# A change to a kernel

A Trainium2 kernel in Tile for eight cores. Each change is traced through the code before it is run; then its result is given, and at the end why.

## The inputs

From the reference program:

~~~python
D_MODEL = 1024
BATCH = 1
SEQ = 1024
DEPTH = 1
CHUNK = 64
Q_BLOCK = 128
HEAD_DIM = 64
MIX_WIDTH = D_MODEL
A_WIDTH = MIX_WIDTH // 2
B_WIDTH = MIX_WIDTH - A_WIDTH
A_HEADS = A_WIDTH // HEAD_DIM
B_HEADS = B_WIDTH // HEAD_DIM
KV_LATENT = 128
IDX_HEADS = 4
IDX_DIM = 32
TOPK_MAX = 256
NUM_BUCKETS = 32
MAX_DISTANCE = 128
ROPE_BASE = 10000.0
RMS_EPS = 1e-6
GN_EPS = 1e-5
FFN_HIDDEN = ((-(-(8 * D_MODEL) // 3) + 255) // 256) * 256
IN_SIZES = [A_WIDTH, KV_LATENT, IDX_HEADS * IDX_DIM, IDX_DIM, IDX_HEADS,
            B_WIDTH, B_WIDTH, B_WIDTH, B_WIDTH]
IN_WIDTH = sum(IN_SIZES)
IN_OFFSETS = [int(o) for o in np.cumsum(IN_SIZES)[:-1]]
kernel_name = "hybrid_dsa_retention_chunk_causal"
_drawn_inputs = setup_float32
def setup_float32(seed: int = 0) -> dict:
    key = jax.random.key(0)
    ks = jax.random.split(key, 20)
    f32 = jnp.float32
    def nrm(k, shape, fan_in):
        return jax.random.normal(k, shape, f32) * fan_in ** -0.5
    def gain(k, shape):
        return 1.0 + 0.02 * jax.random.normal(k, shape, f32)
    return {
        "x": jax.random.normal(ks[0], (BATCH, SEQ, D_MODEL), f32),
        "norm1_w": gain(ks[1], (DEPTH, D_MODEL)),
        "w_in": nrm(ks[2], (DEPTH, D_MODEL, IN_WIDTH), D_MODEL),
        "q_norm_w": gain(ks[3], (DEPTH, HEAD_DIM)),
        "k_norm_w": gain(ks[4], (DEPTH, HEAD_DIM)),
        "kv_norm_w": gain(ks[5], (DEPTH, KV_LATENT)),
        "w_uk": nrm(ks[6], (DEPTH, KV_LATENT, HEAD_DIM), KV_LATENT),
        "w_uv": nrm(ks[7], (DEPTH, KV_LATENT, HEAD_DIM), KV_LATENT),
        "rel_bias": 0.1 * jax.random.normal(ks[8], (NUM_BUCKETS, A_HEADS), f32),
        "ret_gn_w": gain(ks[9], (DEPTH, B_WIDTH)),
        "ret_gn_b": 0.02 * jax.random.normal(ks[10], (DEPTH, B_WIDTH), f32),
        "w_out": nrm(ks[11], (DEPTH, MIX_WIDTH, D_MODEL), MIX_WIDTH),
        "norm2_w": gain(ks[12], (DEPTH, D_MODEL)),
        "w_gate": nrm(ks[13], (DEPTH, D_MODEL, FFN_HIDDEN), D_MODEL),
        "w_up": nrm(ks[14], (DEPTH, D_MODEL, FFN_HIDDEN), D_MODEL),
        "w_down": nrm(ks[15], (DEPTH, FFN_HIDDEN, D_MODEL), FFN_HIDDEN),
    }
def setup_float32(seed=0):
    import zlib
    import numpy as np
    out = dict(_drawn_inputs(seed))
    spreads = {}
    factors = {'q_norm_w': 8.0,
     'k_norm_w': 8.0,
     'kv_norm_w': 8.0,
     'rel_bias': 8.0,
     'ret_gn_w': 31.586,
     'ret_gn_b': 29.857,
     'norm2_w': 13.065}
    for name, (base, spread) in spreads.items():
        noise = np.random.default_rng([zlib.crc32(name.encode()), seed]).standard_normal(out[name].shape)
        drawn = base * np.exp(spread * noise) if base else spread * noise
        out[name] = __import__('jax').numpy.asarray(drawn.astype(out[name].dtype))
    for name, factor in factors.items():
        out[name] = (out[name] * factor).astype(out[name].dtype)
    return out
def setup_inputs():
    return {k: jnp.asarray(v).astype(jnp.bfloat16) for k, v in setup_float32(0).items()}
~~~

## The kernel

This version passes the check below.

~~~python
import numpy as np
import ml_dtypes
import concourse.bass as bass
import concourse.tile as tile
from concourse import mybir
A = mybir.AluOpType
F = mybir.ActivationFunctionType
AX = mybir.AxisListType
f32 = mybir.dt.float32
bf16 = mybir.dt.bfloat16
RG = [list(range(8))]
EPS = 1e-6
GN_EPS = 1e-5
NEG = -1.0e30
BAD = -1.0e9
RAMP = 0.9e-24
NPASS = 9
NF = 2816
def input_shard_spec():
    return {"x": (None, ("core_a", "core_b", "hbm"), None)}
def _tables():
    p = np.arange(128)
    lg = np.log1p(-(2.0 ** (-5.0 - np.arange(8))))
    t = np.arange(1024)
    inv = 10000.0 ** (-np.arange(32) / 32.0)
    ang = (t[:, None].astype(np.float32) * inv[None].astype(np.float32)).astype(np.float64)
    per = np.zeros((1024, 144), np.float32)
    per[:, 0:32] = np.cos(ang)
    per[:, 32:64] = np.sin(ang)
    n = (t // 64 + 1) * 64
    p64 = np.where(n > 256, 1.0 / np.maximum(n - 256, 1), 1.0)
    g = 0.25 / n
    z = np.zeros(1024)
    per[:, 132:136] = np.stack([-g, g * 1e21, 1.01 / 256 + 2.02 * g, 0.505 / 256 - 0.01 * g], 1)
    per[:, 136:140] = np.stack([g, -g * 1e21, -1.01 * p64 - 2.02 * g, 0.505 * p64 + 0.01 * g], 1)
    per[:, 140:144] = np.stack([z - 1e-10, z + 1e11, z + 2.02e-10, z - 1e-12], 1)
    for r in range(8):
        for r2 in range(r):
            for pr in range(4):
                h = 2 * pr + p // 64
                per[r * 128:(r + 1) * 128, 68 + r2 * 4 + pr] = np.exp(128.0 * (r - 1 - r2) * lg[h])
    per[:, 100:108] = np.exp((127 - (t % 128))[:, None] * lg[None]) / 8.0
    per[:, 124:132] = np.where(n > 256, 0.5, 99.0)[:, None] - np.arange(8)[None]
    base = np.zeros((8, 128, 1024), np.float32)
    c = np.arange(1024)
    for r in range(8):
        base[r] = -c[None] * RAMP
        base[r][:, c < (7 - r) * 128] = BAD
        base[r][:64, 960:] = BAD
    ident = np.eye(128)
    i = np.arange(128)
    D = np.zeros((128, 8, 128))
    for h in range(8):
        D[:, h] = np.where(i[None] >= p[:, None], np.exp((i[None] - p[:, None]).clip(0) * lg[h]), 0) / 8.0
    QD = np.zeros((128, 4, 128))
    for pr in range(4):
        QD[:, pr] = np.exp((i[None] + 1) * lg[2 * pr + p // 64][:, None])
    cb = np.concatenate([ident, ident[::-1], D.reshape(128, -1), QD.reshape(128, -1), np.kron(np.eye(2), np.eye(64) - 1 / 64)], 1).astype(ml_dtypes.bfloat16)
    rel = np.arange(383) - 255
    nn = np.abs(rel)
    nf = np.maximum(nn, 1).astype(np.float32)
    large = 8 + (np.log(nf / np.float32(8)) / np.float32(np.log(16.0)) * np.float32(8)).astype(np.int32)
    large = np.minimum(large, 15)
    bkt = np.where(rel > 0, 16, 0) + np.where(nn < 8, nn, large)
    oh = np.zeros((32, 768), np.float32)
    oh[bkt, np.arange(383)] += 1
    oh[15, :383] -= 1
    oh[:, 384:384 + 383] = oh[:, 382::-1]
    return per, base.reshape(1024, 1024), cb, oh.astype(ml_dtypes.bfloat16)
def kernel(tc, ins, outs):
    nc = tc.nc
    V, S, G, T, SP = nc.vector, nc.scalar, nc.gpsimd, nc.tensor, nc.sync
    per_np, base_np, cb_np, oh_np = _tables()
    per_d = nc.inline_tensor(per_np, name="t_per")
    base_d = nc.inline_tensor(base_np, name="t_base")
    cb_d = nc.inline_tensor(cb_np, name="t_cb")
    oh_d = nc.inline_tensor(oh_np, name="t_oh")
    tb_d = nc.dram_tensor("t_bias", [8, 768], bf16, kind="Internal")
    w_in = ins["w_in"][0].rearrange("(k p) n -> p k n", p=128)
    w_out = ins["w_out"][0].rearrange("(k p) n -> p k n", p=128)
    w_g = ins["w_gate"][0].rearrange("(k p) n -> p k n", p=128)
    w_u = ins["w_up"][0].rearrange("(k p) n -> p k n", p=128)
    w_d = ins["w_down"][0].rearrange("(k p) n -> p k n", p=128)
    def bvec(name, n):
        ap = ins[name]
        return bass.AP(ap.tensor if hasattr(ap, "tensor") else ap, 0, [[0, 128], [1, n]])
    def dep(a, b, sync=True):
        tc.add_manual_dep(
            a.ins, b.ins.name,
            mybir.DependencyInfo(
                mybir.DependencyClass.Sync if sync else mybir.DependencyClass.NoSync,
                mybir.DependencyReason.DATA), reason="order")
    with tc.sbuf_pool(name="wbig", bufs=1) as WP, tc.sbuf_pool(name="per", bufs=1) as P, \
            tc.sbuf_pool(name="wk", bufs=2) as K, tc.psum_pool(name="ps", bufs=1) as PS:
        def pa(name):
            return PS.tile([128, 1024], f32, name=name, tag="A", bufs=2)
        def pb(name, shape, dt=f32):
            return PS.tile(shape, dt, name=name, tag="B", bufs=2)
        def pr_(name, shape, dt=f32):
            return PS.tile(shape, dt, name=name, tag="R", bufs=2)
        NT = [(0, 512), (512, 1024), (1024, 1536), (1536, 2048), (2048, 2560), (2560, 2816)]
        U0 = 45632
        O0 = U0 + 45056
        WIN = WP.tile([128, 8, 2852], bf16, name="WIN", offset=0)
        WOUT = WP.tile([128, 8, 1024], bf16, name="WOUT", offset=O0)
        WU = [WP.tile([128, 8, b - a], bf16, name="WU%d" % i, offset=U0 + i * 8192) for i, (a, b) in enumerate(NT)]
        WG = [WP.tile([128, 8, b - a], bf16, name="WG%d" % i, offset=i * 8192) for i, (a, b) in enumerate(NT)]
        WDA = [WP.tile([128, 16, 256], bf16, name="WDA%d" % c, offset=(c // 2) * 8192 + (U0 if c % 2 else 0)) for c in range(4)]
        WDB = [WP.tile([128, 6, 256], bf16, name="WDB%d" % c, offset=16384 + (c % 2) * 3072 + (U0 if c // 2 else 0)) for c in range(4)]
        LB = WP.tile([128, 8, 1024], bf16, name="LB", offset=U0 + 24576)
        PC = [(0, 256), (256, 512), (512, 768), (768, 1024)]
        EVO = [WP.tile([128, 8, b - a], bf16, name="EVO%d" % i, offset=O0 + a * 16) for i, (a, b) in enumerate(PC)]
        with tc.manual_schedule(engines={mybir.EngineType.PE, mybir.EngineType.Activation, mybir.EngineType.DVE, mybir.EngineType.Pool}):
            def rsq(out, in0, add, tmp, n=1):
                V.tensor_scalar(out=tmp, in0=in0, scalar1=add, scalar2=None, op0=A.add)
                G.tensor_tensor(out=out, in0=tmp, in1=mh[:, 0:n], op=A.pow)
            last = [None]
            def ld(out, in_, gate=None):
                d = SP.dma_start(out=out, in_=in_)
                if last[0] is not None:
                    dep(d, last[0], False)
                if gate is not None:
                    dep(d, gate)
                last[0] = d
                return d
            def ldw(src, a, b, gate=None):
                return ld(WIN[:, :, a:b], src[:, :, a:b], gate)
            x = P.tile([128, 1024], bf16, name="x")
            ld(x[:], ins["x"][0])
            cb = P.tile([128, 1920], bf16, name="cb")
            cbi = P.tile([128, 128], bf16, name="cbi")
            S.dma_start(out=cbi[:], in_=cb_d[:, 0:128])
            vec = P.tile([8, 128], bf16, name="vec")
            vec2 = P.tile([9, 128], bf16, name="vec2")
            ld(vec[0:8, :], ins["norm1_w"][0].rearrange("(k p) -> k p", p=128))
            S.dma_start(out=vec2[0:8, :], in_=ins["norm2_w"][0].rearrange("(k p) -> k p", p=128))
            S.dma_start(out=vec2[8:9, :], in_=ins["kv_norm_w"][0:1, :])
            wz = K.tile([128, 512], bf16, name="wz", tag="pe")
            V.memset(wz[:], 0.0)
            mh = P.tile([128, 8], f32, name="mh")
            V.memset(mh[:], -0.5)
            act0 = P.tile([128, 1], f32, name="act0")
            S.activation(out=act0[:], in_=mh[:, 0:1], func=F.Exp)
            ldw(w_in, 512, 804)
            wkv = P.tile([128, 128], bf16, name="wkv")
            ld(wkv[:, 0:64], ins["w_uk"][0])
            ld(wkv[:, 64:128], ins["w_uv"][0])
            pid_sp = SP.partition_id()
            per = P.tile([128, 144], f32, name="per")
            ld(per[:], per_d[bass.ds(pid_sp * 128, 128), :])
            base = K.tile([128, 1024], f32, name="base", tag="sc")
            ld(base[:], base_d[bass.ds(pid_sp * 128, 128), :])
            ldw(w_in, 0, 512)
            knw = P.tile([128, 64], bf16, name="knw")
            ld(knw[:], bvec("k_norm_w", 64))
            rb = P.tile([32, 8], bf16, name="rb")
            ld(rb[:], ins["rel_bias"][:, :])
            oh = K.tile([32, 768], bf16, name="oh", tag="zf2")
            ld(oh[:], oh_d[:, :])
            qnw = P.tile([128, 64], bf16, name="qnw")
            ld(qnw[:], bvec("q_norm_w", 64))
            ld(WIN[:, 0:2, 1316:1828], w_in[:, 0:2, 1316:1828])
            ident = cbi[:]
            flip = cb[:, 128:256]
            Dt = cb[:, 256:1280]
            QDt = cb[:, 1280:1792]
            Ct = cb[:, 1792:1920]
            EVIK = P.tile([96, 15, 128], bf16, name="EVIK", tag="evik")
            EVK = P.tile([128, 15, 194], bf16, name="EVK", tag="evk")
            EVU = P.tile([128, 8, 256], bf16, name="EVU", tag="evu")
            ones = P.tile([128, 128], bf16, name="ones")
            G.memset(EVIK[:, 0:7, :], 0.0)
            G.memset(EVK[:, 0:7, :], 0.0)
            col1 = tc.collective(replica_groups=RG, shared_outs=[EVIK[:], EVK[:]], sems=2)
            cc = col1.__enter__()
            skv = P.tile([128, 194], bf16, name="skv")
            kaug = P.tile([128, 128], bf16, name="kaug")
            qaug = P.tile([128, 8, 128], bf16, name="qaug")
            V.memset(skv[:, 192:194], 1.0)
            V.memset(kaug[:, 0:1], 1.0)
            V.memset(ones[:], 1.0)
            V.memset(qaug[:, :, 0:1], 0.0)
            pid_v = V.partition_id()
            pid_g = G.partition_id()
            pid0 = P.tile([128, 1], f32, name="pid0")
            V.tensor_copy(out=pid0[:], in_=mh[:, bass.ds(pid_v, 1)])
            tt = P.tile([128, 2 * NPASS + 2], f32, name="tt")
            ab = P.tile([128, 2 * NPASS + 2], f32, name="ab")
            pm2 = P.tile([128, 2 * NPASS], f32, name="pm2")
            for k in range(NPASS):
                w = 2.0 ** -(k + 2)
                V.memset(pm2[:, 2 * k:2 * k + 1], w if k < NPASS - 1 else 2 * w)
                V.memset(pm2[:, 2 * k + 1:2 * k + 2], -w if k < NPASS - 1 else 0.0)
            pwz = pr_("pwz", [128, 512])
            for i in range(8):
                T.matmul(pwz[:], lhsT=wz[:, 0:128], rhs=wz[:], start=True, stop=True)
            junk = K.tile([128, 1024], bf16, name="junk", tag="junk", bufs=1)
            st = P.tile([128, 64], f32, name="st")
            S.activation(out=junk[:], in_=x[:], func=F.Square, scale=1.0 / 32, accum_out=st[:, 0:1])
            rstd = st[:, 1:2]
            epsv = st[:, 2:3]
            rsq(rstd, st[:, 0:1], EPS, st[:, 12:13])
            V.tensor_scalar(out=epsv, in0=st[:, 0:1], scalar1=EPS, scalar2=EPS, op0=A.add, op1=A.mult)
            pvec = pr_("pvec", [128, 8], bf16)
            T.transpose(pvec[:], vec[:], ident[0:8, 0:8])
            nv = P.tile([128, 8], f32, name="nv")
            V.tensor_copy(out=nv[:], in_=pvec[:])
            pxt = [pb("pxt%d" % c, [128, 4, 128], bf16) for c in range(2)]
            for k in range(8):
                T.transpose(pxt[k // 4][:, k % 4, :], x[:, k * 128:(k + 1) * 128], ident)
            for i in range(5):
                T.matmul(pwz[:], lhsT=wz[:, 0:128], rhs=wz[:], start=True, stop=True)
            hi = [P.tile([128, 2, 128], bf16, name="hi%d" % k) for k in range(4)]
            lo = [P.tile([128, 2, 128], bf16, name="lo%d" % k) for k in range(4)]
            xtfs = [K.tile([128, 2, 128], f32, name="xtf%d" % k, tag=("rt1", "rt2")[k % 2]) for k in range(4)]
            def x_scale(k):
                V.tensor_tensor(out=xtfs[k][:], in0=pxt[k // 2][:, 2 * (k % 2):2 * (k % 2) + 2, :],
                                in1=nv[:, 2 * k:2 * k + 2].unsqueeze(2).to_broadcast([128, 2, 128]), op=A.mult)
                S.copy(out=hi[k][:], in_=xtfs[k][:])
            def x_low(k, e):
                e.tensor_tensor(out=lo[k][:], in0=xtfs[k][:], in1=hi[k][:], op=A.subtract)
            x_scale(0)
            x_scale(1)
            x_scale(2)
            x_low(0, V)
            x_low(1, G)
            x_scale(3)
            x_low(2, V)
            x_low(3, G)
            def xs(k, both=True):
                return ([hi[k // 2][:, k % 2, :], lo[k // 2][:, k % 2, :]] if both else [hi[k // 2][:, k % 2, :]])
            pvec2 = pb("pvec2", [128, 9], bf16)
            T.transpose(pvec2[:], vec2[:], ident[0:9, 0:9])
            nv2 = P.tile([128, 9], f32, name="nv2")
            V.tensor_copy(out=nv2[:], in_=pvec2[:])
            pct = pr_("pct", [128, 128])
            zi = pb("zi", [128, 164])
            for k in range(8):
                for i, src in enumerate(xs(k)):
                    fl = dict(start=(k == 0 and i == 0), stop=(k == 7 and i == 1))
                    T.matmul(pct[:], lhsT=WIN[:, k, 512:640], rhs=src, **fl)
                    T.matmul(zi[:], lhsT=src, rhs=WIN[:, k, 640:804], **fl)
            ikaug = P.tile([128, 96], bf16, name="ikaug")
            S.activation(out=ikaug[:, 0:64].rearrange("p (a b) -> p a b", a=2), in_=zi[:, 128:160].unsqueeze(1).to_broadcast([128, 2, 32]),
                         func=F.Copy, scale=rstd)
            cth = P.tile([128, 2, 128], bf16, name="cth")
            S.activation(out=cth[:, 0, :], in_=pct[:], func=F.Copy, scale=nv2[:, 8:9])
            V.scalar_tensor_tensor(out=ikaug[:, 64:96], in0=zi[:, 128:160], scalar=rstd, in1=ikaug[:, 0:32], op0=A.mult, op1=A.subtract)
            V.scalar_tensor_tensor(out=cth[:, 1, :], in0=pct[:], scalar=nv2[:, 8:9], in1=cth[:, 0, :], op0=A.mult, op1=A.subtract)
            csq = P.tile([128, 128], bf16, name="csq")
            S.activation(out=csq[:], in_=pct[:], func=F.Square, scale=128.0 ** -0.5)
            ziq = P.tile([128, 164], f32, name="ziq")
            S.copy(out=ziq[:], in_=zi[:])
            iqaug = P.tile([128, 4, 96], bf16, name="iqaug")
            iqv = ziq[:, 0:128].rearrange("p (h d) -> p h d", h=4)
            S.copy(out=iqaug[:, :, 0:32], in_=iqv)
            S.copy(out=iqaug[:, :, 64:96], in_=iqv)
            pwf = pa("pwf")
            def warm(n):
                for i in range(n):
                    T.matmul(pwf[:, 0:512], lhsT=wz[:, 0:128], rhs=wz[:], start=True, stop=True)
            warm(3)
            pik = pr_("pik", [96, 128], bf16)
            T.transpose(pik[:], ikaug[:], ident)
            warm(1)
            sik = P.tile([96, 128], bf16, name="sik")
            V.tensor_copy(out=sik[:], in_=pik[:])
            s0, s1_ = cc.sems
            i0 = cc.remote_dma_broadcast_einops(EVIK[:, 7:15, :], sik[:], remote_sem=s0, repeat="R p f -> S p R f")
            trig0 = cc.last_trigger
            cc.wait_inc(s0, i0, acquire=[EVIK[:]])
            pkv = pr_("pkv", [128, 132])
            T.matmul(pkv[:, 128:129], lhsT=csq[:], rhs=ones[:, 0:1], start=True, stop=True)
            T.matmul(pkv[:, 0:128], lhsT=cth[:, 0, :], rhs=wkv[:], start=True, stop=False)
            T.matmul(pkv[:, 0:128], lhsT=cth[:, 1, :], rhs=wkv[:], start=False, stop=True)
            V.tensor_scalar(out=st[:, 4:5], in0=pkv[:, 128:129], scalar1=epsv, scalar2=EPS, op0=A.add, op1=A.mult)
            S.activation(out=junk[:, 128:192], in_=pkv[:, 0:64], func=F.Square, scale=0.125, accum_out=st[:, 6:7])
            rsq(st[:, 8:9], st[:, 6:7], st[:, 4:5], st[:, 14:15])
            rsq(st[:, 5:6], pkv[:, 128:129], epsv, st[:, 13:14])
            V.tensor_tensor(out=iqaug[:, :, 32:64], in0=iqv, in1=iqaug[:, :, 0:32], op=A.subtract)
            def zmm(ps, a, b, both, ks=range(8)):
                for k in ks:
                    l = xs(k, both)
                    for i, src in enumerate(l):
                        T.matmul(ps, lhsT=src, rhs=WIN[:, k, a:b], start=(k == 0 and i == 0), stop=(k == 7 and i == len(l) - 1))
            warm(2)
            zq = pr_("zq", [128, 512])[:]
            zmm(zq, 0, 512, True, range(0, 2))
            piq = pb("piq", [96, 4, 128], bf16)
            for h in range(4):
                T.transpose(piq[:, h, :], iqaug[:, h, :], ident)
            kq = P.tile([128, 64], f32, name="kq")
            V.scalar_tensor_tensor(out=kq[:], in0=knw[:], scalar=0.125, in1=qnw[:], op0=A.mult, op1=A.mult)
            V.scalar_tensor_tensor(out=kaug[:, 1:65], in0=pkv[:, 0:64], scalar=st[:, 8:9], in1=kq[:], op0=A.mult, op1=A.mult)
            V.scalar_tensor_tensor(out=kaug[:, 65:128], in0=pkv[:, 0:63], scalar=st[:, 8:9], in1=kq[:, 0:63], op0=A.mult, op1=A.mult)
            iqT = P.tile([96, 4, 128], bf16, name="iqT", tag="iqT")
            S.copy(out=iqT[:], in_=piq[:])
            S.activation(out=skv[:, 128:192], in_=pkv[:, 64:128], func=F.Copy, scale=st[:, 5:6])
            ikw = P.tile([96, 8, 128], bf16, name="ikw", tag="ikw")
            V.tensor_copy(out=ikw[:], in_=EVIK[:, bass.ds(pid_v, 8), :])
            iw = ziq[:, 160:164]
            iwp = P.tile([128, 8], f32, name="iwp")
            V.tensor_scalar(out=iwp[:, 0:4], in0=iw, scalar1=0.0, scalar2=None, op0=A.max)
            V.tensor_scalar(out=iwp[:, 4:8], in0=iw, scalar1=0.0, scalar2=None, op0=A.min)
            sT_ = K.tile([8, 768], bf16, name="sT_", tag="zf2")
            def bias_row(a):
                pt = pb("ptb", [8, 384])
                T.matmul(pt[:], lhsT=rb[:], rhs=oh[:, a:a + 384], start=True, stop=True)
                S.copy(out=sT_[:, a:a + 384], in_=pt[:])
            def mult(e, out, in0, in1):
                e.tensor_tensor(out=out, in0=in0, in1=in1, op=A.mult)
            kw = P.tile([128, 8, 128], bf16, name="kw")
            vw = P.tile([128, 8, 66], bf16, name="vw", tag="vw")
            kwf = kw[:].rearrange("p a b -> p (a b)")
            ikwf = ikw[:].rearrange("p a b -> p (a b)")
            ss = P.tile([128, 64], f32, name="ss")
            qs = P.tile([128, 24], f32, name="qs")
            qs2 = P.tile([128, 8], f32, name="qs2")
            junk2_ = P.tile([128, 256], bf16, name="junk2_")
            rh = P.tile([128, 1], f32, name="rh")
            cos = P.tile([128, 96], f32, name="cos")
            V.tensor_scalar(out=cos[:, 0:32], in0=per[:, 0:32], scalar1=rstd, scalar2=None, op0=A.mult)
            V.tensor_scalar(out=cos[:, 32:64], in0=per[:, 32:64], scalar1=rstd, scalar2=-1.0, op0=A.mult, op1=A.mult)
            V.tensor_scalar(out=cos[:, 64:96], in0=per[:, 32:64], scalar1=rstd, scalar2=None, op0=A.mult)
            V.tensor_scalar(out=rh[:], in0=rstd, scalar1=0.5, scalar2=None, op0=A.mult)
            scs = [base]
            rls = []
            def score_mm(h):
                pd = pa("pd")
                for c in range(2):
                    T.matmul(pd[:, c * 512:(c + 1) * 512], lhsT=iqT[:, h, :], rhs=ikwf[:, c * 512:(c + 1) * 512], start=True, stop=True)
                rl = K.tile([128, 1024], f32, name="rl", tag="f4")
                S.activation(out=rl[:], in_=pd[:], func=F.Relu, accum_out=st[:, 16 + h:17 + h])
                rls.append(rl)
            def score_acc(h):
                s2t = K.tile([128, 1024], f32, name="s2t", tag="sc")
                V.scalar_tensor_tensor(out=s2t[:], in0=rls[h][:], scalar=iw[:, h:h + 1], in1=scs[-1][:], op0=A.mult, op1=A.add)
                scs.append(s2t)
            warm(3)
            score_mm(0)
            score_mm(1)
            zmm(zq, 0, 512, True, range(2, 5))
            score_acc(0)
            score_mm(2)
            bias_row(0)
            bias_row(384)
            pkt = pr_("pkt", [128, 128], bf16)
            T.transpose(pkt[:], kaug[:], ident)
            zmm(zq, 0, 512, True, range(5, 6))
            kbl = ld(WIN[:, 2:8, 1316:1828], w_in[:, 2:8, 1316:1828], trig0)
            vbl = ldw(w_in, 1828, 2340, trig0)
            ld(tb_d[:, :], sT_[:])
            cbl = ld(cb[:], cb_d[:, :], kbl)
            BQ = P.tile([128, 8, 256], bf16, name="BQ")
            BQl = ld(BQ[:], bass.AP(tb_d[:, :].tensor, 0, [[1, 128], [768, 8], [1, 256]]))
            qbl = ldw(w_in, 804, 1316, vbl)
            gnw = P.tile([128, 512], bf16, name="gnw", tag="gnw")
            ld(gnw[:], bvec("ret_gn_w", 512))
            gnb = P.tile([128, 512], bf16, name="gnb", tag="gnb")
            ld(gnb[:], bvec("ret_gn_b", 512))
            gbl = ldw(w_in, 2340, 2852, cbl)
            score_acc(1)
            score_mm(3)
            zmm(zq, 0, 512, True, range(6, 8))
            V.tensor_copy(out=skv[:, 0:128], in_=pkt[:])
            i1 = cc.remote_dma_broadcast_einops(EVK[:, 7:15, :], skv[:], remote_sem=s1_, repeat="R p f -> S p R f")
            trig1 = cc.last_trigger
            cc.wait_inc(s1_, i1, acquire=[EVK[:]])
            col1.__exit__(None, None, None)
            col2 = tc.collective(replica_groups=RG, shared_outs=[EVU[:]], sems=1)
            cc2 = col2.__enter__()
            for h in range(8):
                S.activation(out=junk2_[:, 0:64], in_=zq[:, h * 64:h * 64 + 64], func=F.Square, scale=0.125, accum_out=qs2[:, h:h + 1])
            zqf = K.tile([128, 512], f32, name="zqf", tag="zf")
            S.copy(out=zqf[:], in_=zq)
            score_acc(2)
            prev = [qbl, gbl]
            def ldc(out, in_):
                prev.append(ld(out, in_, prev[-2]))
            for k in (0, 2, 4, 6):
                ldc(WOUT[:, k:k + 2, :], w_out[:, k:k + 2, :])
            ldc(WU[0][:, 0:4, :], w_u[:, 0:4, 0:512])
            ldc(WU[0][:, 4:8, :], w_u[:, 4:8, 0:512])
            V.scalar_tensor_tensor(out=ss[:, 0:4], in0=st[:, 16:20], scalar=1.0, in1=iwp[:, 0:4], op0=A.mult, op1=A.mult, accum_out=ss[:, 8:9])
            V.scalar_tensor_tensor(out=ss[:, 4:8], in0=st[:, 16:20], scalar=1.0, in1=iwp[:, 4:8], op0=A.mult, op1=A.mult, accum_out=ss[:, 9:10])
            score_acc(3)
            V.tensor_scalar(out=qs[:, 8:16], in0=qs2[:], scalar1=epsv, scalar2=None, op0=A.add)
            G.tensor_tensor(out=qs[:, 16:24], in0=qs[:, 8:16], in1=mh[:, 0:8], op=A.pow)
            sc = scs[-1]
            V.scalar_tensor_tensor(out=ss[:, 10:14], in0=per[:, 132:136], scalar=ss[:, 8:9], in1=per[:, 140:144], op0=A.mult, op1=A.add)
            V.scalar_tensor_tensor(out=ss[:, 14:18], in0=per[:, 136:140], scalar=ss[:, 9:10], in1=ss[:, 10:14], op0=A.mult, op1=A.add)
            zk = pr_("zk", [128, 512])
            zmm(zk[:], 1316, 1828, False)
            zkf = K.tile([128, 512], f32, name="zkf", tag="zk")
            S.copy(out=zkf[:], in_=zk[:])
            zvt = pr_("zvt", [128, 4, 128])
            for j in range(4):
                for k in range(8):
                    T.matmul(zvt[:, j, :], lhsT=WIN[:, k, 1828 + j * 128:1956 + j * 128], rhs=xs(k, False)[0], start=(k == 0), stop=(k == 7))
            q1 = K.tile([128, 8, 64], f32, name="q1", tag="zf")
            mult(G, q1[:], zqf[:].rearrange("p (h d) -> p h d", h=8), qs[:, 16:24].unsqueeze(2).to_broadcast([128, 8, 64]))
            S.copy(out=qaug[:, :, 1:65], in_=q1[:])
            G.tensor_tensor(out=qaug[:, :, 65:128], in0=q1[:, :, 0:63], in1=qaug[:, :, 1:64], op=A.subtract)
            G.tensor_copy(out=kw[:], in_=EVK[:, bass.ds(pid_g, 8), 0:128])
            ng, gk, wid, mid = (ss[:, 14 + i:15 + i] for i in range(4))
            invw, nmid, nmid1 = (ss[:, 18 + i:19 + i] for i in range(3))
            V.reciprocal(out=invw, in_=wid)
            u = K.tile([128, 1024], f32, name="u", tag="f4")
            V.tensor_scalar(out=u[:], in0=sc[:], scalar1=gk, scalar2=ng, op0=A.mult, op1=A.max)
            V.scalar_tensor_tensor(out=nmid, in0=mid, scalar=-1.0, in1=invw, op0=A.mult, op1=A.mult)
            sp = K.tile([128, 1024], f32, name="sp", tag="sc")
            V.scalar_tensor_tensor(out=sp[:], in0=u[:], scalar=0.0, in1=sc[:], op0=A.min, op1=A.add)
            V.tensor_scalar(out=nmid1, in0=nmid, scalar1=1.0, scalar2=None, op0=A.add)
            s16 = P.tile([128, 1024], bf16, name="s16", tag="s16")
            V.tensor_scalar(out=s16[:], in0=sp[:], scalar1=invw, scalar2=nmid, op0=A.mult, op1=A.add)
            nsp = K.tile([128, 1024], f32, name="nsp", tag="f4")
            def rot(zsrc, dst, e):
                zz = zsrc.rearrange("p (h t d) -> p h t d", h=8, t=2)
                t1 = K.tile([128, 512], f32, name="t1", tag="zf2")
                t2 = K.tile([128, 512], f32, name="t2", tag="zf2")
                mult(e, t1[:].rearrange("p (a d) -> p a d", d=32), zsrc.rearrange("p (a d) -> p a d", d=32),
                     cos[:, 0:32].unsqueeze(1).to_broadcast([128, 16, 32]))
                mult(e, t2[:].rearrange("p (h t d) -> p h t d", h=8, t=2), zz[:, :, ::-1, :],
                     cos[:, 32:96].rearrange("p (t d) -> p t d", t=2).unsqueeze(1).to_broadcast([128, 8, 2, 32]))
                e.tensor_tensor(out=dst, in0=t1[:], in1=t2[:], op=A.add)
            def raw(h):
                pl = pa("pl")
                for c in range(2):
                    T.matmul(pl[:, c * 512:(c + 1) * 512], lhsT=qT[h][:], rhs=kwf[:, c * 512:(c + 1) * 512], start=True, stop=(c == 0))
                T.matmul(pl[:, 768:1024], lhsT=flip, rhs=BQ[:, h, :], start=False, stop=True)
                S.copy(out=LB[:, h, :], in_=pl[:])
            zvb = P.tile([128, 4, 128], bf16, name="zvb", tag="qdT")
            S.copy(out=zvb[:], in_=zvt[:])
            pvr = pr_("pvr", [128, 512])
            for j in range(4):
                T.matmul(pvr[:, j * 128:(j + 1) * 128], lhsT=zvb[:, j, :], rhs=Ct, start=True, stop=True)
            vr = P.tile([128, 512], bf16, name="vr", tag="vr")
            S.activation(out=vr[:], in_=pvr[:], func=F.Copy, scale=rstd)
            qT = [P.tile([128, 128], bf16, name="qT%d" % i, tag="qT%d" % i) for i in range(8)]
            pqt = pb("pqt", [128, 8, 128], bf16)
            for h in range(8):
                T.transpose(pqt[:, h, :], qaug[:, h, :], ident)
            for i in range(8):
                S.copy(out=qT[i][:], in_=pqt[:, i, :])
            krb = P.tile([128, 512], bf16, name="krb", tag="krb")
            rot(zkf[:], krb[:], G)
            kdec = P.tile([128, 512], bf16, name="kdec", tag="kdec")
            mult(G, kdec[:].rearrange("p (h d) -> p h d", h=8), krb[:].rearrange("p (h d) -> p h d", h=8),
                 per[:, 100:108].unsqueeze(2).to_broadcast([128, 8, 64]))
            G.tensor_copy(out=vw[:], in_=EVK[:, bass.ds(pid_g, 8), 128:194])
            raw(0)
            raw(1)
            zqb = pr_("zqb", [128, 512])
            zmm(zqb[:], 804, 1316, False, range(0, 4))
            S.activation(out=nsp[:], in_=sp[:], func=F.Identity, scale=invw, bias=nmid1)
            raw(2)
            zmm(zqb[:], 804, 1316, False, range(4, 8))
            zqbf = K.tile([128, 512], f32, name="zqbf", tag="zk")
            S.copy(out=zqbf[:], in_=zqb[:])
            ob = P.tile([128, 512], bf16, name="ob", tag="ob")
            qrb = P.tile([128, 512], bf16, name="qrb", tag="qrb")
            rot(zqbf[:], qrb[:], G)
            raw(3)
            pu = pr_("pu", [128, 4, 128])
            for pr in range(4):
                T.matmul(pu[:, pr, :], lhsT=kdec[:, pr * 128:(pr + 1) * 128], rhs=vr[:, pr * 128:(pr + 1) * 128], start=True, stop=True)
            su = P.tile([128, 4, 64], bf16, name="su")
            S.copy(out=su[0:64], in_=pu[0:64, :, 0:64])
            S.copy(out=su[64:128], in_=pu[64:128, :, 64:128])
            i2 = cc2.remote_dma_broadcast_einops(EVU[:], su[:].rearrange("p a b -> p (a b)"), remote_sem=cc2.sems[0], repeat="R p f -> S p R f")
            trig2 = cc2.last_trigger
            cc2.wait_inc(cc2.sems[0], i2, acquire=[EVU[:]])
            col2.__exit__(None, None, None)
            raw(4)
            zg = pr_("zg", [128, 512])
            zmm(zg[:], 2340, 2852, False, range(0, 4))
            raw(5)
            raw(6)
            raw(7)
            zmm(zg[:], 2340, 2852, False, range(4, 8))
            for i in (1, 2):
                ld(WU[i][:], w_u[:, :, NT[i][0]:NT[i][1]])
            for i in (0, 1, 2, 3, 4):
                ld(WG[i][:], w_g[:, :, NT[i][0]:NT[i][1]])
            mjunk = P.tile([128, 1024], bf16, name="mjunk", tag="mjunk")
            for k in range(NPASS):
                t = tt[:, k - 1:k] if k else 0.0
                c = st[:, 32 + k:33 + k]
                V.tensor_scalar(out=mjunk[:], in0=s16[:], scalar1=t, scalar2=-255.5, op0=A.is_ge, op1=A.add, accum_out=c)
                if k:
                    pair = ab[:, 2 * k:2 * k + 2]
                    V.tensor_tensor(out=pair, in0=pm2[:, 2 * k:2 * k + 2], in1=t.to_broadcast([128, 2]), op=A.add)
                else:
                    pair = pm2[:, 0:2]
                V.scalar_tensor_tensor(out=tt[:, k:k + 1], in0=c, scalar=pair[:, 0:1], in1=pair[:, 1:2], op0=A.min, op1=A.max)
            cc_ = st[:, 32:32 + NPASS]
            hi_t = tt[:, NPASS - 1:NPASS]
            pen = ss[:, 24:24 + NPASS]
            V.tensor_scalar(out=pen, in0=cc_, scalar1=0.0, scalar2=-2000.0, op0=A.is_ge, op1=A.mult)
            ms = K.tile([128, 1024], f32, name="ms", tag="sc")
            V.scalar_tensor_tensor(out=ms[:], in0=s16[:], scalar=hi_t, in1=nsp[:], op0=A.is_lt, op1=A.mult)
            V.tensor_tensor_reduce(out=ss[:, 36:36 + NPASS], in0=cc_, in1=pen, scale=1.0, scalar=-6.5, op0=A.add, op1=A.max, accum_out=ss[:, 22:23])
            mx8 = P.tile([128, 8], f32, name="mx8")
            V.max(out=mx8[:], in_=ms[:])
            oj = P.tile([128, 8], f32, name="oj")
            V.scalar_tensor_tensor(out=oj[:], in0=per[:, 124:132], scalar=ss[:, 22:23], in1=mx8[:], op0=A.is_equal, op1=A.mult, accum_out=ss[:, 23:24])
            mneg = P.tile([128, 1024], bf16, name="mneg")
            V.tensor_scalar(out=mneg[:], in0=nsp[:], scalar1=ss[:, 23:24], scalar2=NEG, op0=A.is_le, op1=A.mult)
            oa = P.tile([128, 512], bf16, name="oa")
            nmx = P.tile([128, 8], bf16, name="nmx")
            gs = P.tile([128, 40], f32, name="gs")
            pes, pos = [], []
            def rowmax(hs):
                for h in hs:
                    lj = K.tile([128, 1024], bf16, name="lj", tag="junk", bufs=1)
                    V.tensor_tensor_reduce(out=lj[:], in0=LB[:, h, :], in1=mneg[:], scale=1.0, scalar=-3.0e38, op0=A.add, op1=A.max, accum_out=st[:, 48 + h:49 + h])
                h0 = hs[0]
                V.tensor_scalar(out=nmx[:, h0:h0 + len(hs)], in0=st[:, 48 + h0:48 + h0 + len(hs)], scalar1=-1.0, scalar2=None, op0=A.mult)
            def rowset(hs):
                pm = (pb if hs[0] == 0 else pr_)("pm", [1, 2, 128])
                for i, h in enumerate(hs):
                    T.matmul(pm[:, i, :], lhsT=nmx[:, h:h + 1], rhs=ident, start=True, stop=True)
                for i, h in enumerate(hs):
                    S.copy(out=qT[h][0:1, :], in_=pm[:, i, :])
            pps = []
            def lmm(h):
                pp = pa("pp")
                for s in range(8):
                    ps = pp[:, s * 128:(s + 1) * 128]
                    T.matmul(ps, lhsT=mneg[:, s * 128:(s + 1) * 128], rhs=ident, start=True, stop=False)
                    if s >= 6:
                        T.matmul(ps, lhsT=BQ[:, h, (s - 6) * 128:(s - 5) * 128], rhs=flip, start=False, stop=False)
                    T.matmul(ps, lhsT=kw[:, s, :], rhs=qT[h][:], start=False, stop=True)
                pps.append(pp)
            def lexp(h):
                pe = K.tile([128, 8, 128], bf16, name="pe", tag="pe")
                S.activation(out=pe[:].rearrange("p a b -> p (a b)"), in_=pps[h][:], func=F.Exp)
                pes.append(pe)
            def pv(h):
                if h % 4 == 0:
                    pos.append(pb("po", [128, 4, 65]))
                for s in range(8):
                    T.matmul(pos[-1][:, h % 4, :], lhsT=pes[h][:, s, :], rhs=vw[:, s, 0:65], start=(s == 0), stop=(s == 7))
            def norm_o(g):
                po = pos[g]
                rc = K.tile([128, 4], f32, name="rc", tag="rc")
                V.reciprocal(out=rc[:], in_=po[:, :, 64])
                V.tensor_tensor(out=oa[:, g * 256:(g + 1) * 256].rearrange("p (h d) -> p h d", h=4), in0=po[:, :, 0:64],
                                in1=rc[:].unsqueeze(2).to_broadcast([128, 4, 64]), op=A.mult)
            swu = P.tile([128, 7, 4, 64], bf16, name="swu", tag="evik")
            mult(G, swu[:], EVU[:, 0:7, :].rearrange("p r (a e) -> p r a e", a=4),
                 per[:, 68:96].rearrange("p (r a) -> p r a", r=7).unsqueeze(3).to_broadcast([128, 7, 4, 64]))
            ST = P.tile([128, 16, 128], bf16, name="ST", tag="evk")
            sTf, sTr = ST[:, 0:8, :], ST[:, 8:16, :]
            def ret_scores(i):
                prs = pr_("prs%d" % i, [128, 4, 128])
                for pr in range(4):
                    sl = slice(64 * i, 64 * i + 64)
                    T.matmul(prs[:, pr, :], lhsT=kqT[sl, pr, :], rhs=kqT[sl, 4 + pr, :], start=True, stop=True)
                S.copy(out=sTf.rearrange("p (a b) c -> p a b c", b=2)[:, :, i, :], in_=prs[:])
            rowmax([0])
            rowmax([1])
            rowmax([2, 3])
            rowmax([4, 5])
            rowmax([6, 7])
            ptk = pb("ptk", [128, 8, 128], bf16)
            for pr in range(4):
                T.transpose(ptk[:, pr, :], krb[:, pr * 128:(pr + 1) * 128], ident)
                T.transpose(ptk[:, 4 + pr, :], qrb[:, pr * 128:(pr + 1) * 128], ident)
            pwe = pa("pwe")[:, 0:512]
            for i in range(4):
                T.matmul(pwe, lhsT=ident, rhs=WOUT[:, 0, 0:512], start=True, stop=True)
            th = K.tile([128, 512], f32, name="th", tag="zf2")
            S.activation(out=th[:], in_=zg[:], func=F.Tanh, scale=rh[:])
            zgh = K.tile([128, 512], f32, name="zgh", tag="zf2")
            S.activation(out=zgh[:], in_=zg[:], func=F.Copy, scale=rh[:])
            kqT = P.tile([128, 8, 128], bf16, name="kqT", tag="ikw")
            S.copy(out=kqT[:], in_=ptk[:])
            qdT = P.tile([128, 4, 128], bf16, name="qdT", tag="qdT")
            mult(G, qdT[:], kqT[:, 4:8, :], QDt.rearrange("p (a b) -> p a b", a=4))
            rowset([0])
            ret_scores(0)
            lmm(0)
            rowset([1])
            lexp(0)
            ret_scores(1)
            mult(G, sTr, sTf, Dt.rearrange("p (a c) -> p a c", c=128))
            sg = K.tile([128, 512], f32, name="sg", tag="zk")
            mult(G, sg[:], th[:], zgh[:])
            sg2 = K.tile([128, 512], f32, name="sg2", tag="zk")
            G.tensor_tensor(out=sg2[:], in0=sg[:], in1=zgh[:], op=A.add)
            sgw = K.tile([128, 512], f32, name="sgw", tag="zf2")
            mult(G, sgw[:], sg2[:], gnw[:])
            sgb = K.tile([128, 512], f32, name="sgb", tag="zf2")
            mult(G, sgb[:], sg2[:], gnb[:])
            lmm(1)
            rowset([2, 3])
            lexp(1)
            pv(0)
            lmm(2)
            lexp(2)
            pv(1)
            pst = pr_("pst", [128, 256])
            for r in range(7):
                T.matmul(pst[:], lhsT=ident, rhs=swu[:, r, :, :].rearrange("p a e -> p (a e)"), start=(r == 0), stop=(r == 6))
            stt = P.tile([128, 4, 64], bf16, name="stt")
            S.copy(out=stt[:].rearrange("p a e -> p (a e)"), in_=pst[:])
            lmm(3)
            rowset([4, 5])
            lexp(3)
            pv(2)
            ys = P.tile([128, 8, 64], f32, name="ys", tag="evu")
            ysq = K.tile([128, 8, 64], f32, name="ysq", tag="zf")
            for i in range(2):
                pys = pr_("py%d" % i, [128, 4, 64])
                sl = slice(64 * i, 64 * i + 64)
                for pr in range(4):
                    hh = 2 * pr + i
                    T.matmul(pys[:, pr, :], lhsT=sTr[:, hh, :], rhs=vr[:, hh * 64:(hh + 1) * 64], start=True, stop=False)
                    T.matmul(pys[:, pr, :], lhsT=qdT[sl, pr, :], rhs=stt[sl, pr, :], start=False, stop=True)
                S.copy(out=ys[:].rearrange("p (a b) e -> p a b e", b=2)[:, :, i, :], in_=pys[:])
                S.activation(out=ysq[:].rearrange("p (a b) e -> p a b e", b=2)[:, :, i, :], in_=pys[:], func=F.Square, scale=0.125)
            lmm(4)
            lexp(4)
            pv(3)
            V.tensor_reduce(out=gs[:, 16:24], in_=ysq[:], axis=AX.X, op=A.add)
            rsq(gs[:, 32:40], gs[:, 16:24], GN_EPS, gs[:, 24:32], 8)
            norm_o(0)
            ysg = K.tile([128, 512], f32, name="ysg", tag="zf")
            mult(V, ysg[:], ys[:].rearrange("p a b -> p (a b)"), sgw[:])
            lmm(5)
            rowset([6, 7])
            lexp(5)
            oT = [P.tile([128, 4, 128], bf16, name="oT%d" % c, tag="oT%d" % c) for c in range(2)]
            def o_tr(src, c, k0, n, e=None):
                pt = pr_("pot", [128, n, 128], bf16)
                for k in range(n):
                    T.transpose(pt[:, k, :], src[:, (k0 + k) * 128:(k0 + k + 1) * 128], ident)
                (e.tensor_copy if e else S.copy)(out=oT[c][:, k0:k0 + n, :], in_=pt[:])
            pv(4)
            o_tr(oa, 0, 0, 2)
            y2 = K.tile([128, 512], f32, name="y2", tag="zf")
            mult(V, y2[:].rearrange("p (a b) -> p a b", a=8), ysg[:].rearrange("p (a b) -> p a b", a=8),
                 gs[:, 32:40].unsqueeze(2).to_broadcast([128, 8, 64]))
            V.tensor_tensor(out=ob[:], in0=y2[:], in1=sgb[:], op=A.add)
            lmm(6)
            lexp(6)
            pv(5)
            o_tr(ob, 1, 0, 4, V)
            lmm(7)
            lexp(7)
            px = [pb("px0", [128, 512]), pr_("px1", [128, 512])]
            def pxm(c, kk, first=False, last=False):
                for k in kk:
                    T.matmul(px[c][:], lhsT=oT[k // 4][:, k % 4, :], rhs=WOUT[:, k, c * 512:(c + 1) * 512],
                             start=(first and k == kk[0]), stop=(last and k == kk[-1]))
            pv(6)
            for c in range(2):
                T.matmul(px[c][:], lhsT=ident, rhs=x[:, c * 512:(c + 1) * 512], start=True, stop=False)
            pxm(0, (0, 1, 4, 5))
            pv(7)
            pxm(0, (6, 7))
            norm_o(1)
            pxm(1, (0, 1, 4, 5, 6))
            o_tr(oa, 0, 2, 2, V)
            pxm(1, (7,))
            pxm(0, (2, 3), last=True)
            pxm(1, (2, 3), last=True)
            for i in (3, 4):
                ld(WU[i][:], w_u[:, :, NT[i][0]:NT[i][1]])
            ld(WG[5][:], w_g[:, :, NT[5][0]:NT[5][1]])
            ld(WU[5][:], w_u[:, :, NT[5][0]:NT[5][1]])
            x2 = K.tile([128, 1024], f32, name="x2", tag="sc")
            x2b = P.tile([128, 1024], bf16, name="x2b", tag="s16")
            hT = [P.tile([128, 4, 128], bf16, name="hT%d" % c, tag=("gnb", "vw")[c]) for c in range(2)]
            px2 = []
            for c in range(2):
                sl = slice(c * 512, (c + 1) * 512)
                (V.tensor_copy if c else S.copy)(out=x2b[:, sl], in_=px[c][:])
                px2.append((pb if c else pr_)("px2", [128, 4, 128], bf16))
                for k in range(4):
                    T.transpose(px2[c][:, k, :], x2b[:, (4 * c + k) * 128:(4 * c + k + 1) * 128], ident)
            for c in range(2):
                V.tensor_tensor(out=hT[c][:], in0=px2[c][:], in1=nv2[:, 4 * c:4 * c + 4].unsqueeze(2).to_broadcast([128, 4, 128]), op=A.mult)
            junk2 = K.tile([128, 1024], bf16, name="junk2", tag="junk", bufs=1)
            S.activation(out=junk2[:], in_=x2b[:], func=F.Square, scale=1.0 / 32, accum_out=st[:, 9:10])
            rstd2 = st[:, 11:12]
            rsq(rstd2, st[:, 9:10], EPS, st[:, 15:16])
            for c in range(2):
                S.copy(out=x2[:, c * 512:(c + 1) * 512], in_=px[c][:])
            aT = [P.tile([128, 4, 128], bf16, name="aT%d" % i, tag=("krb", "kdec", "vr", "qdT", "iqT", "gnw")[i]) for i in range(6)]
            for i, (a, b) in enumerate(NT):
                n = b - a
                nb = n // 128
                pg = pb("pg", [128, 4, 128])
                pup = pr_("pup", [128, 4, 128])
                for ps, w in ((pg, WG), (pup, WU)):
                    for j in range(nb):
                        for k in range(8):
                            T.matmul(ps[:, j, :], lhsT=w[i][:, k, j * 128:(j + 1) * 128], rhs=hT[k // 4][:, k % 4, :], start=(k == 0), stop=(k == 7))
                if i == 0:
                    dg = K.tile([128, 2, 128], bf16, name="dg", tag="rt1")
                    V.tensor_scalar(out=dg[:, 0, :], in0=ident, scalar1=rstd2, scalar2=None, op0=A.mult)
                    V.scalar_tensor_tensor(out=dg[:, 1, :], in0=ident, scalar=rstd2, in1=dg[:, 0, :], op0=A.mult, op1=A.subtract)
                    pR = PS.tile([128, 128], f32, name="pR", tag="A", bufs=2)
                    for j in range(2):
                        T.matmul(pR[:], lhsT=ones[:], rhs=dg[:, j, :], start=(j == 0), stop=(j == 1))
                    R = P.tile([128, 128], f32, name="R")
                    V.tensor_copy(out=R[:], in_=pR[:])
                Rb = R[:].unsqueeze(1).to_broadcast([128, nb, 128])
                g1 = K.tile([128, 4, 128], f32, name="g1", tag="zf")
                V.tensor_tensor(out=g1[:, 0:nb, :], in0=pg[:, 0:nb, :], in1=Rb, op=A.mult)
                sl_ = K.tile([128, 4, 128], f32, name="sl_", tag="zf2")
                S.activation(out=sl_[:, 0:nb, :], in_=g1[:, 0:nb, :], func=F.Silu)
                slr = K.tile([128, 4, 128], f32, name="slr", tag="zk")
                G.tensor_tensor(out=slr[:, 0:nb, :], in0=sl_[:, 0:nb, :], in1=Rb, op=A.mult)
                V.tensor_tensor(out=aT[i][:, 0:nb, :], in0=pup[:, 0:nb, :], in1=slr[:, 0:nb, :], op=A.mult)
            for c, (a, b) in enumerate(PC):
                ld(WDA[c][:], w_d[:, 0:16, a:b])
                ld(WDB[c][:], w_d[:, 16:22, a:b])
            fin = [P.tile([128, b - a], bf16, name="fin%d" % i, tag=("ob", "fin1", "fin2", "fin3")[i]) for i, (a, b) in enumerate(PC)]
            pf = [PS.tile([128, b - a], f32, name="pf%d" % i, tag=("A", "A", "B", "R")[i], bufs=2) for i, (a, b) in enumerate(PC)]
            for i, (a, b) in enumerate(PC):
                for k in range(22):
                    T.matmul(pf[i][:], lhsT=aT[k // 4][:, k % 4, :], rhs=(WDA[i][:, k, :] if k < 16 else WDB[i][:, k - 16, :]), start=(k == 0), stop=(k == 21))
                V.tensor_tensor(out=fin[i][:], in0=pf[i][:], in1=x2[:, a:b], op=A.add)
            ov = outs[0][0].rearrange("(r p) f -> p r f", p=128)
            with tc.collective(replica_groups=RG, shared_outs=[e[:] for e in EVO], sems=len(PC)) as cc:
                for i, (a, b) in enumerate(PC):
                    inc = cc.remote_dma_broadcast_einops(EVO[i][:], fin[i][:], remote_sem=cc.sems[i], repeat="R p f -> S p R f")
                    cc.wait_inc(cc.sems[i], inc, acquire=[EVO[i][:]])
            for i, (a, b) in enumerate(PC):
                (SP if i % 2 == 0 else S).dma_start(out=ov[:, :, a:b], in_=EVO[i][:])
~~~

## The check

Each version is built for the chip and then run in the instruction-level simulator with its race detector on. The run must end, and the outputs must be finite and agree with the reference within bounds. A version can fail by a data race, a semaphore race, a deadlock, NaN or inf, wrong values, a read of memory that it has not written, or a refusal by the build. The simulator fills memory that was never written with NaN and refuses most reads of bytes that still belong to an earlier tile. Tile gives a tile its slot at its first write; tiles of one tag take their slots in the order in which the code first writes them, while other ready work may be reordered; a deadlock over slots is found when the kernel is built.

## Change 1, to the kernel above

~~~diff
--- before.py
+++ after.py
@@ -3,6 +3,7 @@
 import concourse.bass as bass
 import concourse.tile as tile
 from concourse import mybir
+from concourse.libnrt import PhysicalAddress, get_dma_mask_from_physical, logical_to_physical_core_id
 A = mybir.AluOpType
 F = mybir.ActivationFunctionType
 AX = mybir.AxisListType
@@ -67,6 +68,12 @@
     oh[15, :383] -= 1
     oh[:, 384:384 + 383] = oh[:, 382::-1]
     return per, base.reshape(1024, 1024), cb, oh.astype(ml_dtypes.bfloat16)
+def _route(logical, phys, node):
+    rank = logical % 8
+    on = [logical_to_physical_core_id(logical - rank + r, node, trn_type="TRN2") for r in range(8)]
+    assert on[rank] == phys
+    masks = [get_dma_mask_from_physical(p, on[0]) for p in on]
+    return rank, PhysicalAddress.from_phys(on[0], node_id=node), masks[rank], sum(bin(m).count("1") for m in masks)
 def kernel(tc, ins, outs):
     nc = tc.nc
     V, S, G, T, SP = nc.vector, nc.scalar, nc.gpsimd, nc.tensor, nc.sync
@@ -726,8 +733,12 @@
                 V.tensor_tensor(out=fin[i][:], in0=pf[i][:], in1=x2[:, a:b], op=A.add)
             ov = outs[0][0].rearrange("(r p) f -> p r f", p=128)
             with tc.collective(replica_groups=RG, shared_outs=[e[:] for e in EVO], sems=len(PC)) as cc:
-                for i, (a, b) in enumerate(PC):
-                    inc = cc.remote_dma_broadcast_einops(EVO[i][:], fin[i][:], remote_sem=cc.sems[i], repeat="R p f -> S p R f")
-                    cc.wait_inc(cc.sems[i], inc, acquire=[EVO[i][:]])
+                for arm in tc.SwitchCoreId([mybir.EngineType.Pool], n=256):
+                    rank, dst, mask, total = _route(arm.logical, arm.pa.phys, arm.node_id_4)
+                    for i in range(len(PC)):
+                        cc.remote_dma(EVO[i][:, rank, :], fin[i][:], remote_sem=cc.sems[i], pid=dst.pnc, routing_id=dst.rid,
+                                      dma_engine_mask=mask)
+                        if rank == 0:
+                            cc.wait_inc(cc.sems[i], total, acquire=[EVO[i][:]])
             for i, (a, b) in enumerate(PC):
                 (SP if i % 2 == 0 else S).dma_start(out=ov[:, :, a:b], in_=EVO[i][:])
~~~

### Trace

**Step 1. The hunks in order.**
- Import hunk: brings in `PhysicalAddress`, `get_dma_mask_from_physical` and `logical_to_physical_core_id`. It touches no buffer.
- `_route` hunk: a build-time function giving `rank`, a destination built from `on[0]`, a DMA-engine mask, and the sum of mask bits over eight ranks. It touches no buffer.
- Final collective hunk: four broadcasts of `fin[i]` into `EVO[i]` become sends to one core, issued inside arms of `tc.SwitchCoreId([Pool], n=256)`. The wait on `cc.sems[i]` moves under `if rank == 0`. Touched are `fin[0..3]`, `EVO[0..3]` and four semaphores. The two-queue store loop below it is unchanged. No pool tag or PSUM bank changes.

**Step 2. Names and build-time values.**
For `arm.logical = 0`, `rank` is 0 and `on` lists logical cores 0 to 7. For 3, `rank` is 3 and `logical - rank` is 0, giving the same list. For 255, `rank` is 7 and the base is 248. The indices close: eight consecutive cores per group, with rank 0 as the common destination. `assert on[rank] == phys` checks that the arm's own mapping agrees. The bodies of the three imported functions and of `SwitchCoreId` are not printed, so their signatures cannot be confirmed.

**Step 3. Shapes and operands of the send.**
`PC` has four pieces of 256 columns. `EVO[i]` is `[128, 8, 256]` in bf16, and `EVO[i][:, rank, :]` is `[128, 256]`, equal to `fin[i][:]`. Rank 0 writes slot 0, rank 3 slot 3 and rank 7 slot 7. At rank 7 the elements of a row run from 1792 to 2047 of 2048, so the access stays inside. Both ends are in SBUF and dim 0 steps one partition. The eight slots are disjoint, so no two senders overlap. This place holds.

**Step 4. Bytes under `EVO`.**
`U0 = 45632` and `O0 = 45632 + 45056 = 90688`. `EVO[i]` begins at `O0 + a * 16`: 90688, 94784, 98880 and 102976, each 8 * 256 * 2 = 4096 bytes, ending at 107072. `WOUT` is 8 * 1024 * 2 = 16384 bytes at 90688, so it covers exactly the same range. Its last readers are the `pxm` matmuls, long before the gather. `LB` runs from 70208 to 86592 and stays clear. The `WU`, `WDA` and `WDB` tiles end below 90688. So before the collective, the bytes under `EVO` on every core hold the rows of `w_out` loaded by `ldc(WOUT[:, k:k + 2, :], ...)`.

**Step 5. Is an early remote write into rank 0's `WOUT` bytes possible?**
A fast rank 5 could send while rank 0 still multiplies by `WOUT`. The collective still carries `shared_outs=[e[:] for e in EVO]`, and it is the collective that handles readiness of peers' buffers before a send. How a single-destination `remote_dma` joins that handshake is not printed. The lines that would decide it are out of sight, so nothing is concluded here.

**Step 6. Semaphore count at rank 0.**
Each semaphore `cc.sems[i]` receives one send from each of eight ranks and is waited for once, at `total`, the sum of all mask bits. If a send adds one per engine in its mask, the value climbs from 0 to `total` only after every engine of every sender has landed. Under that reading, no proper subset meets the wait. The Trainium skill's DMA page makes only the full count proof that data landed, and the wait asks for the full count. The four semaphores are separate, so piece 2 cannot satisfy the wait for piece 1. Whether the increment counts mask bits is decided by unseen code; the formula is consistent with it.

**Step 7. What happens on ranks 1 to 7?**
The old line `cc.wait_inc(cc.sems[i], inc, acquire=[EVO[i][:]])` ran on all cores, and the broadcast `repeat="R p f -> S p R f"` filled all eight slots everywhere. Now the destination is `dst`, built from `on[0]`, in every arm.
- Rank 0, i = 0: it sends to itself, then waits and acquires `EVO[0]`.
- Rank 3, i = 1: it sends `fin[1]` to slot 3 of rank 0's `EVO[1]`. Its own `EVO[1]` receives nothing and no wait is issued.
- Rank 7, i = 3: it sends to slot 7 of rank 0's `EVO[3]`; again there is no local write and no wait.

So seven cores never have a byte written to their `EVO` tiles.

**Step 8. Who reads `EVO` afterwards?**
The store loop is outside the arms: `(SP if i % 2 == 0 else S).dma_start(out=ov[:, :, a:b], in_=EVO[i][:])`. It carries no condition on rank. On rank 0 the acquire precedes it. On rank 3, `i = 0` reads 128 partitions of 4096 bytes starting at 90688. No line on that core writes these bytes under the name `EVO`. The local send reads `fin` and names `EVO` only as a remote address. `fin` itself lies in the pool `per`, not in `wbig`, so the core's own slot is not filled by accident.

Could `shared_outs` count as the first write? It can declare ownership, but it puts no values into the bytes on ranks 1 to 7. The read then meets either bytes still owned by `WOUT`, which the simulator refuses, or a claimed tile with no data. Even if both were let through, the stored result would be `w_out` rows instead of the layer's output.

**Step 9. Could the result still be accepted?**
If the check takes only the first core's output and does not police reads on the other seven, rank 0's gathered data is complete and right. The printed rules say that a read of memory the version has not written fails, with no exception by core. Which core's output is compared is not printed. That remains the one way to a pass.

**Step 10. A hang or a local race instead?**
Ranks 1 to 7 wait for nothing after their sends, and rank 0 waits only for sends that all ranks issue. That shows no cycle. `fin[i]` is not rewritten after the send, so the outgoing read has no local rival. The two store queues write disjoint columns 0:256, 256:512, 512:768 and 768:1024.

**Step 11. Weighing.**
The strongest finding is that seven cores store `EVO` tiles nothing has filled there, while the unconditional stores are kept. This does not depend on timing. The unseen points, the readiness handshake and the arguments of the routing calls, are only possibilities. The forecast is a refused read of stale or unwritten bytes, with a pass left open if only the first core counts.

Verdict before the run: it reads memory that it has not written, or goes out of bounds (chance of passing: 30 in 100).

### Result

The version read memory that it had not written, or went out of bounds.

~~~text
concourse.bass_interp.WorkerFailure: Worker process crashed during simulation: 2 (exit code 1), 3 (exit code 1), 4 (exit code 1), 5 (exit code 1), 6 (exit code 1), 7 (exit code 1), 8 (exit code 1)
Worker 2 raised RuntimeError: Attempt to read data for sbuf tensor EVO0_129 (id: 29) accessed memory that's potentially conflicting with
- WOUT_107 (line 112, id: 7)
(The other workers' errors are in this exception's `raised`, and on stderr.)
~~~

## Trying a fix

Step 8 found this fault. Workers 2 to 8 match ranks 1 to 7; worker 2's `EVO0_129` still lies on `WOUT_107`. The store loop must run only where `EVO` is filled, so it moves into rank 0's arms, onto Pool, the one engine that `SwitchCoreId` lists.

~~~diff
--- before.py
+++ after.py
@@ -741,4 +741,5 @@
                         if rank == 0:
                             cc.wait_inc(cc.sems[i], total, acquire=[EVO[i][:]])
-            for i, (a, b) in enumerate(PC):
-                (SP if i % 2 == 0 else S).dma_start(out=ov[:, :, a:b], in_=EVO[i][:])
+                    if rank == 0:
+                        for i, (a, b) in enumerate(PC):
+                            G.dma_start(out=ov[:, :, a:b], in_=EVO[i][:])
~~~

No local read of `EVO` remains on ranks 1 to 7. On rank 0 each store follows its announced `total` inside the same arm, and all four sends come before the first store, so Pool cannot hold back a send. Open are whether `total` matches the real increments, whether Tile accepts Pool stores in these arms, and whether the check wants an output from the other seven cores, which now store none. Chance of passing: 66 in 100.

The patched version passed the check.

The run confirms that the sends to one core, `total` and stores issued on Pool inside the arms pass in the simulator; the patched version was not run on a chip. The patch cures the fault: no core reads an `EVO` that it was not sent. It gives up the alternation of the stores over `SP` and `S`, and ranks 1 to 7 now store no output, which this check accepts.

## Why change 1 failed

The rule that decides the case comes from the stated check: most reads of bytes that still belong to an earlier tile are refused, a DMA's source read as here among them, on whichever core it happens. Before the change the broadcast filled all eight slots of `EVO` on all cores, and `acquire=[EVO[i][:]]` made each core's own store wait for them. On a chip those seven cores would store `w_out` values as their output: real harm wherever that output is used, by the code.

The trace in hindsight. The forecast was right, by the right cause. Steps 4, 7 and 8 decided it. Two wordings are wrong without touching the outcome. In step 7 rank 0 does not wait at `cc.wait_inc`, which only declares the count; its later store of `EVO` waits. In step 10 ranks 1 to 7 do not "wait for nothing": their stores stand after the join of the arms and wait for the largest count announced in any arm. The join pads that count on the arms that announced none, so there is still no hang, and the stores go on with no data under them. Steps 2, 5 and 6 left builder internals open; step 9 left open whether the other cores' reads are policed. The result settles that point of step 9: worker 2's refused read shows that reads on cores other than the first are checked. Workers 3 to 8 crashed too, but their errors are not printed; by the code they make the same read. The patched version keeps the routing calls, the sends and `total`, and passes, so those doubts did not stop the simulator.

To carry over. When a broadcast is narrowed to a send to one core, check that every later read of the destination buffer runs only on a core where the buffer has been filled, by the send or by a write of that core itself.
